# A change to a kernel

A Trainium2 kernel in raw Bass. Each change is traced through the code before it is run; then its result is given, and at the end why.

## The inputs

From the reference program:

~~~python
D_MODEL = 1024
BATCH = 1
SEQ = 256
DEPTH = 1
PLE_DIM = 256
MLA_HEADS = 8
QK_NOPE_DIM = 64
QK_ROPE_DIM = 32
V_HEAD_DIM = 64
Q_LORA_RANK = 384
KV_LORA_RANK = 256
ROPE_THETA = 10000.0
Q_BLOCK = 128
CONV_CHANNELS = 512
CONV_WIDTH = 31
MLA_WIDTH = MLA_HEADS * V_HEAD_DIM
D_MIX = MLA_WIDTH + CONV_CHANNELS
IN_PROJ_DIM = Q_LORA_RANK + KV_LORA_RANK + QK_ROPE_DIM + 2 * CONV_CHANNELS
D_FF = 2816
FFN_CONV_WIDTH = 3
NORM_EPS = 1e-6
DEPTH_2 = 2
CHUNK = 64
N_META = 16
DIFF_HEADS = 4
DIFF_HEAD_DIM = 64
DIFF_V_DIM = 2 * DIFF_HEAD_DIM
FOX_HEADS = 8
FOX_HEAD_DIM = 64
DIFF_QK_W = DIFF_HEADS * 2 * DIFF_HEAD_DIM
DIFF_V_W = DIFF_HEADS * DIFF_V_DIM
FOX_W = FOX_HEADS * FOX_HEAD_DIM
EVEN_IN_W = 2 * DIFF_QK_W + DIFF_V_W + 3 * FOX_W + FOX_HEADS
EVEN_MIX_W = DIFF_V_W + FOX_W
RET_HEADS = 4
RET_QK_DIM = D_MODEL // RET_HEADS
RET_V_DIM = 2 * RET_QK_DIM
RET_QK_W = RET_HEADS * RET_QK_DIM
RET_V_W = RET_HEADS * RET_V_DIM
RET_IN_W = 2 * RET_QK_W + 2 * RET_V_W
def setup_inputs(seed=0):
    out = dict(first_inputs(seed))
    for name, value in second_inputs(seed + 1).items():
        if name != "x":
            out[name + "_2"] = value
    return out
def setup_inputs(seed=0):
    import zlib
    import numpy as np
    out = dict(_drawn_inputs(seed))
    spreads = {}
    factors = {'g_q_a': 4.571,
     'g_kv_a': 3.035,
     'conv_b': 3.192,
     'conv_ln_b': 17.382,
     'ffn_dw_b': 8.0,
     'g_ple': 3.215,
     'diff_lambda_2': 5.55,
     'diff_subln_g_2': 35.53,
     'conv_ln_g': 2.726}
    for name, (base, spread) in spreads.items():
        noise = np.random.default_rng([zlib.crc32(name.encode()), seed]).standard_normal(out[name].shape)
        drawn = base * np.exp(spread * noise) if base else spread * noise
        out[name] = __import__('jax').numpy.asarray(drawn.astype(out[name].dtype))
    for name, factor in factors.items():
        out[name] = (out[name] * factor).astype(out[name].dtype)
    return out
~~~

## The kernel

This version passes the check below. Parts that the changes do not touch are left out, as marked.

~~~python
from contextlib import ExitStack
import numpy as np
import concourse.bass as bass
from concourse import mybir
F32 = mybir.dt.float32
F32R = mybir.dt.float32r
I32 = mybir.dt.int32
ALU = mybir.AluOpType
ACT = mybir.ActivationFunctionType
P = 128
D = 1024
KD = D // P
N1 = 256
# ... lines 14 to 19 left out
CT = CONV_C // P
# ... lines 21 to 71 left out
OUTS = [i for i, (t, d, h, m) in enumerate(UNITS) if not d or m == 1]
ORDER = {i: n for n, i in enumerate(OUTS)}
# ... lines 74 to 127 left out
def build(nc, a, out):
    with ExitStack() as ctx:
# ... lines 130 to 150 left out
        acc1 = sb("acc1", [P, N2])
        acc2 = sb("acc2", [P, N2])
# ... lines 153 to 163 left out
        ones = sb("ones", [P, P])
# ... lines 165 to 215 left out
        cv = m1("cv", [P, CT, N1])
# ... lines 217 to 243 left out
        f0h, f0l = (nc.alloc_sbuf_tensor_at(name, [P, FT2, XS], F32R, offset=f0_at + 4 * n * FT2 * XS)[:, :, 0:N2]
                    for n, name in enumerate(("f0h", "f0l")))
# ... lines 246 to 267 left out
        rsum = (acc1, acc2)
# ... lines 269 to 289 left out
        spread, moments = acc1[:, 0:48].rearrange("p (t n) -> p t n", t=2), acc1[:, 64:68].rearrange("p (t n) -> p t n", t=2)
        log_var, inv_dev = (acc2[:, 2 * n:2 * n + 2] for n in range(2))
# ... lines 292 to 295 left out
        ps_all = ctx.enter_context(nc.psum_tensor("ps", [P, 8, 512], F32))
        ps = [ps_all[:, b, :] for b in range(8)]
# ... lines 298 to 310 left out
        dve_chain, act_chain = sem("dve_chain"), sem("act_chain")
# ... lines 312 to 316 left out
        taps_landed, conv_acc, c_mid = [sem("taps_landed0"), sem("taps_landed1")], sem("conv_acc"), sem("c_mid")
        conv_out, csq_ready, cstat_ready, cvar_ready, cnorm_ready = sem("conv_out"), sem("csq_ready"), sem("cstat_ready"), sem("cvar_ready"), sem("cnorm_ready")
# ... lines 319 to 376 left out
        def _(sp):
# ... lines 378 to 397 left out
            def deep(name, w, depth):
# ... lines 399 to 401 left out
                def turn(i):
                    for u in range(2):
                        for j, kt in enumerate(kts):
# ... lines 405 to 472 left out
            for j, col in enumerate((0, 512, 768)):
# ... lines 474 to 476 left out
            for j, col in enumerate([0, 256, 512, 768, 1024, 1280, 1536, 1792, 2048, 2304, 2560, 2816]):
# ... lines 478 to 486 left out
            deep("ret_out", a["ret_w_out_2"][0], 16)
            loop("ffn_up1", 16, a["ffn_w1_2"][1], KD)
            for j in range(16):
                c, q = C0["ffn_down1"] + j, j % 8
                columns(c, c % 2, a["ffn_w2_2"][1][4 * q * P:(4 * q + 4) * P, :], 4, 512 * (j // 8), 512)
            def store(t, cols):
                sp.dma_start(out[0, P * t:P * t + P, cols], tok[:, t, cols]).then_inc(stored, 16)
            for n, (t, cols) in enumerate(((0, HALF_B), (0, HALF_A), (1, HALF_A), (1, HALF_B))):
                sp.wait_ge(out_ready, n + 1)
                store(t, cols)
            sp.wait_ge(stored, 64)
        @block.gpsimd
        def _(pool):
            nc.gpsimd.memset(ones[:], 1.0).then_inc(set_up, 1)
            nc.gpsimd.memset(ones_row[:], 1.0).then_inc(set_up, 1)
            nc.gpsimd.memset(eps[:, 0:1], EPS1).then_inc(set_up, 1)
            nc.gpsimd.memset(eps[:, 1:2], LN_EPS).then_inc(set_up, 1)
            nc.gpsimd.memset(eps[:, 2:3], 1.0).then_inc(set_up, 1)
            nc.gpsimd.memset(conv_in[:, :, 0:TAPS - 1], 0.0).then_inc(set_up, 1)
            nc.gpsimd.memset(conv_in[:, :, TAPS - 1 + N1:], 0.0).then_inc(set_up, 1)
            nc.gpsimd.memset(cw_rows[:, :, TG - 1, :], 0.0).then_inc(set_up, 1)
            def sums(n, values=None, cols=slice(0, N1), step=1):
                for k in range(0, SUMMED[n], step):
                    pool.wait_ge(sq_ready, KD * n + k + 1)
                    if k == 0:
                        wait(pool, stat_ready, n)
                        if values is not None:
                            nc.gpsimd.tensor_copy(acc1[:, cols], values[:, k, cols])
                        nc.gpsimd.tensor_copy(acc2[:, cols], sq[:, k % 2, cols]).then_inc(acc_ready, 1)
                    else:
                        pool.wait_ge(acc_ready, ACC0[n] + k)
                        if values is not None:
                            nc.gpsimd.tensor_tensor(acc1[:, cols], acc1[:, cols], values[:, k, cols], ALU.add)
                        nc.gpsimd.tensor_tensor(acc2[:, cols], acc2[:, cols], sq[:, k % 2, cols], ALU.add).then_inc(acc_ready, 1)
            sums(S_X)
            pool.dma_start(eye[:], a["c_eye"]).then_inc(const_in, 16)
            pool.dma_start(mask1[:], a["c_mask1"]).then_inc(const_in, 16)
            for m in range(CT):
                pool.wait_ge(g_sig, m + 1)
                nc.gpsimd.tensor_tensor(conv_in[:, m, TAPS - 1:TAPS - 1 + N1], ta[:, m % 2, 0:N1], ra[:, m % 2, 0:N1], ALU.mult)\
                    .then_inc(conv_in_ready, 1)
            pool.wait_ge(conv_in_ready, CT)
            pool.wait_ge(krope_mul, 1)
            nc.gpsimd.tensor_copy(kt_[NOPE:P, :, :], rope_t[NOPE:P, 0, :].unsqueeze(1).broadcast_to([P - NOPE, HEADS, N1])).then_inc(krope_ready, 1)
            pool.wait_ge(krope_ready, 1)
            pool.wait_ge(csq_ready, 2)
            pool.wait_ge(conv_out, 2)
            nc.gpsimd.tensor_tensor(acc1[:, 0:N1], cv[:, 0, :], cv[:, 1, :], ALU.add)
            nc.gpsimd.tensor_tensor(acc2[:, 0:N1], sq6[:, 0, :], sq6[:, 1, :], ALU.add).then_inc(conv_acc, 1)
            pool.wait_ge(csq_ready, 3)
            pool.wait_ge(conv_out, 3)
# ... lines 538 to 547 stand in the diff
            pool.wait_ge(mm_done, CHUNK_END[c - 2])
            pool.wait_ge(w_hi_ready, 2 * c)
            for s in range(2):
                nc.gpsimd.tensor_copy(w_half(whi, c, s), raw_half(raw, c, s)).then_inc(w_hi_ready, 1)
            pool.wait_ge(cnorm_ready, 1)
            for m in range(CT):
                nc.gpsimd.tensor_tensor(cv[:, m, :], cv[:, m, :], mu[:, 0:N1], ALU.subtract).then_inc(c_mid, 1)
            pool.wait_ge(cnorm_ready, 2)
            for m in (2, 3):
                pool.wait_ge(c_mid, CT)
                nc.gpsimd.tensor_tensor(cv[:, m, :], cv[:, m, :], musq[:, 0:N1], ALU.mult).then_inc(c_mid, 1)
            for m in range(CT):
                pool.wait_ge(c_hi, m + 1)
                nc.gpsimd.tensor_tensor(x1l[:, 4 + m, :], sq6[:, m, :], f32(x1h[:, 4 + m, :]), ALU.subtract).then_inc(c_ready, 1)
            pool.dma_start(f_bias[:], a["even_f_bias_2"].rearrange("a b -> b a")).then_inc(gates_in, 16)
            pool.dma_start(wf[:], a["even_w_in_2"][0].rearrange("(k p) n -> p k n", p=P)[:, :, 3072:3080]).then_inc(gates_in, 16)
            sums(S_MIX)
            sums(S_PRE, step=2)
            def gated(i):
                for u in range(2):
                    m = 2 * i + u
                    pool.wait_ge(ge_ready, m + 1)
                    wait(pool, f_ready, m - 1)
                    nc.gpsimd.tensor_tensor(fa[:, u, 0:N1], ra[:, 2 + u, 0:N1], ta[:, u, 0:N1], ALU.mult).then_inc(f_mul, 1)
                    if u == 1 or not is_first(i):
                        gated_low(m - 1, 1 - u)
            def gated_low(m, u):
                pool.wait_ge(f_hi, m + 1)
                nc.gpsimd.tensor_tensor(f1l[:, at(m), :], fa[:, u, 0:N1], f32(f1h[:, at(m), :]), ALU.subtract).then_inc(f_ready, 1)
            repeat(pool, FT // 2, gated)
            gated_low(FT - 1, (FT - 1) % 2)
            sums(S_E)
            sums(S_FFN)
            def alibi_of(hd, done):
                pool.wait_ge(mm_done, done)
                pool.dma_start(alibi[:, hd], a["c_alibi"][:, hd]).then_inc(const_in, 16)
            alibi_of(0, E0["ple_gate"] + 1)
            pool.wait_ge(near_in, 48)
            for t in (0, 2):
                nc.gpsimd.memset(ve[64:P, t, :], 0.0).then_inc(rows_set, 1)
            pool.wait_ge(rows_set, 2)
            nc.gpsimd.tensor_tensor(sel[:, :], ident[:, 0:8], ident[:, 32:40], ALU.add).then_inc(rows_set, 1)
            pool.wait_ge(rows_set, 3)
            for n0 in range(0, N2, P):
                ins = nc.gpsimd.tensor_scalar(fgs[:, n0:min(n0 + P, N2)], ones[:, 0:min(P, N2 - n0)], 0.0, None, ALU.mult)
            ins.then_inc(rows_set, 1)
            alibi_of(1, E0["ple_gate"] + 3)
            alibi_of(2, E0["ple_gate"] + 4)
            pool.wait_ge(h_ready, 2 * KD)
            pool.wait_ge(rows_set, 4)
            nc.gpsimd.memset(e_mem[64:P, 4 * N2:4 * N2 + 6 * P], 0.0).then_inc(rows_set, 1)
# ... lines 599 to 666 left out
            for hd in range(RH):
                for q in range(1, 4):
# ... lines 669 to 671 left out
                    nc.gpsimd.tensor_tensor(rsum[hd % 2][:, LAST], rsum[hd % 2][:, LAST], rsq[:, n % 2, LAST], ALU.add).then_inc(rsum_ready, 1)
# ... lines 673 to 680 left out
            for n, name in enumerate(("ln_g_2", "ln_b_2")):
# ... lines 682 to 684 left out
        def _(act):
# ... lines 686 to 744 left out
            def raw_columns(j):
                for n, name in enumerate(("ln_g_2", "ln_b_2")):
# ... lines 747 to 780 left out
            for j, width in enumerate((QLORA, KVLORA)):
# ... lines 782 to 793 left out
            for m in range(CT):
                if m >= 2:
                    split_rope_at(C0["q"] + m - 2, 3 * 4, QHEAD, 2 * 4)
                act.wait_ge(g_scaled, m + 1)
                wait(act, conv_in_ready, m - 1)
                A(ra[:, m % 2, 0:N1], tb[:, m % 2, 0:N1], ACT.Sigmoid).then_inc(g_sig, 1)
            act.wait_ge(pt_done, 1)
            A(ph[:, :, :], ps[5][:, :].rearrange("p (k n) -> p k n", k=2), ACT.Copy).then_inc(p_hi, 1)
            for j in range(4):
                act.wait_ge(mm_done, E0["q"] + j + 1)
                A(qt[0:NOPE, 2 * j:2 * j + 2, :], both("q", j)[0:NOPE], ACT.Copy).then_inc(q_ready, 1)
                if j == 1:
                    split_heads_at(C0["kv"])
            for j in range(2):
                act.wait_ge(mm_done, E0["kv"] + j + 1)
                for m in range(2):
                    ins = A(kt_[0:NOPE, 4 * j + m:4 * j + 4:2, :], both("kv", j)[NOPE * m:NOPE * m + NOPE], ACT.Copy)
                ins.then_inc(k_ready, 1)
            nc.scalar.preload_act_table_set("natural_log_exp_and_others")
            act.wait_ge(mm_done, E0["kv"] + 3)
            for t in range(2):
                A(v1[:, t, :], ps[2 * ((P0["kv"] + 2) % 2) + t][:, :], ACT.Copy).then_inc(v_ready, 1)
            def conv_square(m):
                act.wait_ge(conv_out, m + 1)
                A(sq6[:, m, :], cv[:, m, :], ACT.Square).then_inc(csq_ready, 1)
            for i in range(LOOP1):
                if T1_LAG <= i < 16 + T1_LAG:
                    u = i - T1_LAG
                    n = UNITS1[u][0] + 1
                    act.wait_ge(t_done, u + 1)
                    wait(act, pv_done, u - 1)
                    A(pt1[:, u % 2, 0:n, :], ps[TURNED[u % 2]][:, 0:n * P].rearrange("p (k n) -> p k n", k=n), ACT.Copy).then_inc(pT_ready, 1)
                if i < 16:
                    w = P * (UNITS1[i][0] + 1)
                    act.wait_ge(max_ready, i + 1)
                    wait(act, t_done, i - 3)
                    A(p1[:, i % 4, 0:w], s1[:, i % 2, 0:w], ACT.Exp, bias=small[:, i, 1:2], scale=-1.0,
                      accum_out=small[:, i, 2:3]).then_inc(p_exp, 1)
                for m in range(CT):
                    if i == taps_done(m):
                        conv_square(m)
                if i in PLE_HI_AT:
                    split_aside(C0["ple"], pw_hi, PLE_HI_AT.index(i))
                if i in MIX_HI_AT:
                    split_at(C0["mix_out"], (MIX_HI_AT.index(i),))
                if i == CSTAT_AT + 1:
                    act.wait_ge(cstat_ready, 1)
                    link(A(mu[:, 0:N1], ps[6][:, 0:N1], ACT.Copy, scale=1.0 / CONV_C))
                    A(musq[:, 0:N1], mu[:, 0:N1], ACT.Square).then_inc(cnorm_ready, 1)
                if i == CSTAT_AT + 3:
# ... lines 844 to 850 stand in the diff
                    first, last, t = O_TILES[n]
                    act.wait_ge(ot1_done, n + 1)
                    A(x1h[:, first:last, P * t:P * t + P], ps[O_BANK[n]][:, P * first:P * last].rearrange("p (k n) -> p k n", n=P), ACT.Copy).then_inc(o_hi, 1)
                if i in (18, 19):
                    pair = ((0, 1), (2, 3))[i - 18]
                    for m in pair:
                        act.wait_ge(cn_ready, m + 1) if m < 2 else act.wait_ge(c_mid, CT + m - 1)
                        A(sq6[:, m, :], cv[:, m, :], ACT.Silu, bias=c2("conv_ln_b", m), scale=c2("conv_ln_g", m)).then_inc(silu_ready, 1)
                    for m in pair:
                        act.wait_ge(silu_ready, m + 1)
                        A(x1h[:, 4 + m, :], sq6[:, m, :], ACT.Copy).then_inc(c_hi, 1)
            nc.scalar.preload_act_table_set("natural_log_exp_and_others")
            act.wait_ge(w_hi_ready, 2 * (C0["mix_out"] + 2))
            def e_out(j):
                act.wait_ge(mm_done, E0["ple"] + j + 1)
                for m in range(2):
                    ins = A(e[:, 2 * j + m, :], ps[e_bank(j) + m][:, 0:N1], ACT.Copy)
                ins.then_inc(e_late, 1)
            for j in range(4):
                if j == 2:
                    split_aside(C0["gate_up"], fw_hi, 0)
                    split_aside(C0["gate_up"], fw_hi, 1)
                elif j < 2:
                    split_at(C0["mix_out"] + j + 2)
                for m in range(2):
                    if j < 3:
                        squares(S_MIX, 2 * j + m, y[:, 2 * j + m, 0:N1])
                    else:
                        squares(S_MIX, 2 * j + m, ps[2 * ((P0["mix_out"] + j) % 2) + m][:, 0:N1], done=E0["mix_out"] + 4)
            split_at(C0["gate_up"] + 1)
            rms(S_MIX)
            e_out(1)
            e_out(2)
            for k in range(KD):
                act.wait_ge(tile_ready, TILES[S_PRE] + k + 1)
                A(x1h[:, k, :], h[:, k, META:], ACT.Copy, scale=c1("g_ffn_pre", k)).then_inc(xh_ready, 1)
                squares(S_PRE, k, h[:, k, META:])
                if k == 0:
                    e_out(3)
                if k in (3, 5):
                    c = C0["gate_up"] + 2
                    split_hi(c % 2, c // 2, CHUNK_END[C0["mix_out"] + 2], (k // 2 - 1,))
            rms(S_PRE)
            nc.scalar.preload_act_table(ACT.Gelu_apprx_tanh)
            def gelu_at(m, u):
                act.wait_ge(taps_ready, m + 1)
                A(ra[:, 2 + u, 0:N1], tb[:, u, 0:N1], ACT.Gelu_apprx_tanh, bias=col2[:, at(3 * FT + m)]).then_inc(ge_ready, 1)
            def gated_high(m, u):
                act.wait_ge(f_mul, m + 1)
                A(f1h[:, at(m), :], fa[:, u, 0:N1], ACT.Copy).then_inc(f_hi, 1)
# ... lines 901 to 1036 left out
            for c in range(8):
                for k, i in enumerate(WITH[c]):
# ... lines 1039 to 1156 left out
        def _(dve):
# ... lines 1158 to 1223 left out
            def angle():
# ... lines 1225 to 1227 left out
                link(V.tensor_scalar(ang[R, 1, :], ang[R, 0, :], turn[R, 1:2], turn[R, 2:3], ALU.mult, ALU.add))
                link(V.tensor_scalar(ang[R, 1, :], ang[R, 1, :], magic, None, ALU.add))
                link(V.tensor_scalar(ang[R, 1, :], ang[R, 1, :], magic, None, ALU.subtract))
            def angle_rest():
                link(V.scalar_tensor_tensor(ang[R, 2, :], ang[R, 1, :], -p_1, ang[R, 0, :], ALU.mult, ALU.add))
                link(V.scalar_tensor_tensor(ang[R, 2, :], ang[R, 1, :], -p_2, ang[R, 2, :], ALU.mult, ALU.add))
                link(V.scalar_tensor_tensor(ang[R, 2, :], ang[R, 1, :], -p_3, ang[R, 2, :], ALU.mult, ALU.add))
                link(V.tensor_scalar(ang[R, 2, :], ang[R, 2, :], turn[R, 3:4], turn[R, 4:5], ALU.add, ALU.min))
                V.tensor_scalar(ang[R, 2, :], ang[R, 2, :], -3.1415925, None, ALU.max).then_inc(ang_ready, 1)
            def columns_out():
# ... lines 1238 to 1241 left out
                for j in range(2):
                    V.tensor_tensor_reduce(var[0:1, 64 * j:64 * j + 64], lam_rows[:, 128 * j:128 * j + 64], lam_rows[:, 128 * j + 64:128 * j + 128],
                                           1.0, 0.0, ALU.mult, ALU.add, lam_s[:, j:j + 1]).then_inc(lam_sum, 1)
# ... lines 1245 to 1288 left out
                query_rope(0)
            conv_input(3, first_rope)
            def tap_columns(m):
                shape = [P, TG * TS, 32]
                V.tensor_tensor(diag[m], eye[:, :].unsqueeze(1).broadcast_to(shape),
                                cw[:, TG * TS * m:TG * TS * (m + 1)].unsqueeze(2).broadcast_to(shape), ALU.mult).then_inc(diag_ready, 1)
            for j in range(1, 4):
                query_rope(j)
                if j == 1:
                    split_heads_at(C0["kv"])
            dve.wait_ge(p_hi, 1)
            V.tensor_tensor(pl[:, :, :], ps[5][:, :].rearrange("p (k n) -> p k n", k=2), f32(ph[:, :, :]), ALU.subtract).then_inc(p_ready, 1)
            link(V.tensor_tensor(rope_t[R, 0, :], qkv[R, 5, :], trig, ALU.mult))
            V.tensor_copy(rope_t[NOPE:QHEAD, 1, :], rope_t[QHEAD:P, 0, :])
            link(V.tensor_copy(rope_t[QHEAD:P, 1, :], rope_t[NOPE:QHEAD, 0, :]))
            V.tensor_tensor(rope_t[R, 0, :], rope_t[R, 0, :], rope_t[R, 1, :], ALU.add).then_inc(krope_mul, 1)
            dve.wait_ge(lam_exp, 1)
            link(V.tensor_tensor(lam_s[:, 5:6], lam_s[:, 2:3], lam_s[:, 3:4], ALU.subtract))
            V.tensor_scalar(lam_s[:, 4:5], lam_s[:, 5:6], LAM_INIT, None, ALU.add).then_inc(lam_one, 1)
            dve.wait_ge(const_in, 32)
            for m in range(CT):
                tap_columns(m)
            def conv_evac(m):
                dve.wait_ge(conv_pe, m + 1)
                V.tensor_scalar(cv[:, m, :], ps[7 - m % 2][:, 0:N1], c2("conv_b", m), None, ALU.add).then_inc(conv_out, 1)
            for i in range(LOOP1):
                if i < 16:
                    w = P * (UNITS1[i][0] + 1)
                    dve.wait_ge(s_done, i + 1)
                    wait(dve, p_exp, i - 1)
                    V.tensor_tensor_reduce(s1[:, i % 2, 0:w], ps[SCORES[i % 2]][:, 0:w], mask1[:, N1 - w:N1], -SC1, 3.0e38,
                                           ALU.add, ALU.min, small[:, i, 1:2]).then_inc(max_ready, 1)
                for m in range(CT):
                    if i == taps_done(m):
                        conv_evac(m)
                if 1 <= i < 17:
                    u = i - 1
                    dve.wait_ge(p_exp, u + 1)
                    V.reciprocal(small[:, u, 3:4], small[:, u, 2:3]).then_inc(p_sum, 1)
                if N1_LAG <= i < 16 + N1_LAG:
                    u = i - N1_LAG
                    t, hd = UNITS1[u]
                    dve.wait_ge(pv_done, u + 1)
                    dve.wait_ge(p_sum, u + 1)
                    V.tensor_scalar(o_tok[:, t, VDIM * hd:VDIM * hd + VDIM], ps[2 + u % 2][:, 0:VDIM], small[:, u, 3:4], None,
                                    ALU.mult).then_inc(o_norm, 1)
                if i in PLE_LO_AT:
                    split_aside(C0["ple"], pw_hi, pw_lo, (PLE_LO_AT.index(i),))
                if i in MIX_LO_AT:
                    n = MIX_LO_AT.index(i)
                    split_at(C0["mix_out"] + n // 2, (n % 2,))
                if i == CSTAT_AT + 2:
                    dve.wait_ge(cnorm_ready, 1)
                    V.scalar_tensor_tensor(var[:, 0:N1], ps[6][:, N1:2 * N1], 1.0 / CONV_C, musq[:, 0:N1], ALU.mult, ALU.subtract).then_inc(cvar_ready, 1)
                if i in (CSTAT_AT + 4, CSTAT_AT + 6):
                    dve.wait_ge(cnorm_ready, 2)
                    m = (i - CSTAT_AT - 4) // 2
                    dve.wait_ge(c_mid, m + 1)
                    V.tensor_tensor(cv[:, m, :], cv[:, m, :], musq[:, 0:N1], ALU.mult).then_inc(cn_ready, 1)
                if i == FIRST_E_AT[-1] + 1:
                    dve.wait_ge(e_first, 1)
                    V.tensor_copy(e[:, 0:2, :], ps[6][:, :].rearrange("p (k n) -> p k n", k=2)).then_inc(e_copied, 1)
                if i in LO1_AT:
                    n = LO1_AT.index(i)
                    first, last, t = O_TILES[n]
                    dve.wait_ge(o_hi, n + 1)
                    lo, hi = (x[:, first:last, P * t:P * t + P] for x in (x1l, x1h))
                    V.tensor_tensor(lo, ps[O_BANK[n]][:, P * first:P * last].rearrange("p (k n) -> p k n", n=P), f32(hi), ALU.subtract).then_inc(o_ready, 1)
            split_at(C0["mix_out"] + 1, (1,))
            def post_norm(n, gain, done, signal, posts, between=None):
                base, gain_in, x0 = done
                dve.wait_ge(rstd_ready, n + 1)
                for k in range(KD + 1):
                    if between is not None:
                        between(k)
                    if k < KD:
                        if k >= 2:
                            dve.wait_ge(signal, base + k - 1)
                        V.scalar_tensor_tensor(ta[:, k % 2, 0:N1], y[:, k, 0:N1], c1(gain, k), rstd[:, n % 3, 0:N1],
                                               ALU.mult, ALU.mult).then_inc(post_ready, 1)
                    if k >= 1:
                        x_low(x0, k - 1, h[:, k - 1, META:], gain_in and c1(gain_in, k - 1))
                    if k < KD:
                        dve.wait_ge(post_ready, posts + k + 1)
                        V.tensor_tensor(h[:, k, META:], h[:, k, META:], ta[:, k % 2, 0:N1], ALU.add).then_inc(signal, 1)
            for j in range(4):
                dve.wait_ge(mm_done, E0["mix_out"] + j + 1)
                for m in range(2):
                    if j == 3:
                        dve.wait_ge(sq_ready, KD * S_MIX + 2 * j + m + 1)
                    V.tensor_copy(y[:, 2 * j + m, 0:N1], ps[2 * ((P0["mix_out"] + j) % 2) + m][:, 0:N1]).then_inc(tile_ready, 1)
                if j == 1:
                    dve.wait_ge(lam_done, 1)
                    link(V.tensor_scalar(neg_lam[:, :], ps[4][:, 0:1], -1.0, None, ALU.mult))
                if j < 3:
                    split_at(C0["mix_out"] + j + 2)
            V.memset(gt[:, :, 0:2], 0.0)
            split_at(C0["gate_up"] + 1, (0,))
            split_at(C0["gate_up"] + 1, (1,))
            post_norm(S_MIX, "g_mix_post", (TILES[S_PRE], "g_ffn_pre", X_FFN), tile_ready, 0)
            split_at(C0["gate_up"] + 2)
            r_pre = rstd[:, S_PRE % 3, 0:N1]
            dve.wait_ge(rstd_ready, S_PRE + 1)
            def gate_up(i):
                for u in range(2):
                    m = 2 * i + u
# ... lines 1395 to 1404 left out
                    V.scalar_tensor_tensor(fa[:, 2 + u, 0:N1], gt[:, u, 1:1 + N1], col2[:, at(FT + m)], ra[:, u, 0:N1],
                                           ALU.mult, ALU.add).then_inc(t1_ready, 1)
                    dve.wait_ge(t1_ready, m + 1)
                    V.scalar_tensor_tensor(tb[:, u, 0:N1], gt[:, u, 2:2 + N1], col2[:, at(2 * FT + m)], fa[:, 2 + u, 0:N1],
                                           ALU.mult, ALU.add).then_inc(taps_ready, 1)
# ... lines 1410 to 1438 left out
            def residual(n, name, per, j, x0, cols):
                def columns(i):
                    if i > 0:
                        return
                    if j < 3:
                        dve.wait_ge(gb_hi, j + 1)
                        for c, gain in enumerate(("ln_g_2", "ln_b_2")):
# ... lines 1446 to 1449 left out
                def put(k, bank):
                    V.scalar_tensor_tensor(y[:, k, cols], h[:, k, cols], ALPHA, bank[:, 0:size(cols)], ALU.mult, ALU.add).then_inc(tile_ready, 1)
# ... lines 1452 to 1458 left out
            for j in range(4):
                for k in (2 * j, 2 * j + 1):
# ... lines 1461 to 1463 left out
                    V.tensor_tensor(h[:, k, META:], h[:, k, META:], ta[:, k % 2, 0:N1], ALU.add).then_inc(h_ready, 1)
# ... lines 1465 to 1486 left out
            V.tensor_scalar(fg[:, 0, :], ps[7][0:8, 0:N2], f_bias[:, 0:1], None, ALU.add).then_inc(fz_ready, 1)
            def forget_gates(i):
                if i == GATES + 1:
                    dve.wait_ge(fl_ready, 1)
                    link(V.scalar_tensor_tensor(fg[:, 1, :], fg[:, 0, :], 0.0, fg[:, 3, :], ALU.min, ALU.subtract))
                    link(V.tensor_tensor_scan(fg[:, 2, :], ones_row[:, :], fg[:, 1, :], 0.0, ALU.mult, ALU.add))
# ... lines 1493 to 1497 left out
            def even_unit(i):
                forget_gates(i)
                diff_norm(i - NORM)
                if i < len(UNITS):
# ... lines 1502 to 1506 left out
                    V.tensor_tensor_reduce(s2[0:n, i % 2, 0:w], ps[score_bank(i)][0:n, 0:w], mask, -SC2, 3.0e38,
                                           ALU.add, ALU.min, small[0:n, i, 1:2]).then_inc(u_max, 1)
                if 1 <= i <= len(UNITS):
# ... lines 1510 to 1515 left out
                    if diff and m == 1:
                        link(V.tensor_tensor(inv, inv, neg_lam[0:n, :], ALU.mult))
                        dve.wait_ge(u_alone, ORDER[u] + 1)
                        V.scalar_tensor_tensor(pu, pu, inv, p2[(u - 1) % P2][0:n, 0:w], ALU.mult, ALU.add).then_inc(u_pn, 1)
# ... lines 1520 to 1537 left out
            def even_value_tiles(c):
                v = VALUE_CHUNKS.index(c)
                dve.wait_ge(even_v_turned, v + 1)
                for t, (q0, n) in enumerate(TOK):
                    V.tensor_copy(ve[0:n, t, 256 * v:256 * v + 256], ps[2 * (c % 2) + t // 2][0:n, 256 * (t % 2):256 * (t % 2) + 256]).then_inc(ve_ready, 1)
            for c in range(8):
                for k, i in enumerate(WITH[c]):
# ... lines 1545 to 1563 left out
            def layer_apply(n, j, k, cols):
                V.tensor_tensor(y[:, at(k), cols], y[:, at(k), cols], mu[:, cols], ALU.add).then_inc(sub_ready, 1)
                dve.wait_ge(sub_ready, KD * j + k + 1)
                V.tensor_tensor(y[:, at(k), cols], y[:, at(k), cols], rstd[:, n % 3, cols], ALU.mult).then_inc(norm_ready, 1)
            def raw_tiles(event, bank, slot, n, done, used, cols):
# ... lines 1569 to 1571 left out
                for m in range(2):
                    V.scalar_tensor_tensor(ta[:, m, cols], mu[:, cols], ps[bank + m][:, w:w + 1], ps[bank + m][:, 0:w], ALU.mult, ALU.add).then_inc(raw_sub, 1)
# ... lines 1574 to 1669 left out
            def token_rows(t, cols):
                half = cols.start // 512
                b, c0 = 2 * ((P0["ffn_down1"] + half) % 2) + t, cols.start % 512
                return V.scalar_tensor_tensor(tok[:, t, cols], tok[:, t, cols], ALPHA, ps[b][:, c0:c0 + size(cols)], ALU.mult, ALU.add)
# ... lines 1674 to 1677 left out
            def scaled(t, cols):
                V.scalar_tensor_tensor(tok[:, t, cols], tok[:, t, cols], inv_dev[:, t:t + 1], gains[:, 1, cols], ALU.mult, ALU.add).then_inc(out_ready, 1)
# ... lines 1680 to 1707 left out
            link(V.tensor_tensor(tok[:, 1, B_LAST], tok[:, 1, B_LAST], ps[4][:, 0:256], ALU.add))
# ... lines 1709 to 1716 left out
        def _(pe):
            T = nc.tensor
            rows_x, rows_q, rows_o, rows_e, rows_r, rows_f = (xh, xl), (qxh, qxl), (xoh, xol), (xeh, xel), (xrh, xrl), (f0h, f0l)
            rows_x1, rows_f1, rows_g1 = (x1h, x1l), (f1h, f1l), (g1h, g1l)
            def three(dst, w, x, first, last):
                T.matmul(dst, w[0], x[0], start=first, stop=False)
                T.matmul(dst, w[0], x[1], start=False, stop=False)
                return T.matmul(dst, w[1], x[0], start=False, stop=last)
# ... lines 1725 to 1727 left out
            def product(c, slot, outs, x, at_x, cols, kt=KD, k0=0, first=True, last=True, ready=None, order=None, half_at=None, beside=None):
                order = order or range(kt)
                halves = 0
                for n, k in enumerate(order):
# ... lines 1732 to 1761 left out
            def outputs_deep(name, n, at_x, x, depth, ready, behind=None):
                kts = [min(8, depth - 8 * j) for j in range((depth + 7) // 8)]
                for i in range(0, 2):
                    for u in range(2):
                        pe.wait_ge(tile_ready, TILES[n] + 4 * i + 2 * u - 2)
                        for q, kt in enumerate(kts):
# ... lines 1768 to 1772 left out
            def stat(n, cols=None):
# ... lines 1774 to 1776 left out
                sums = [(ps[5], acc1, lambda k: y[:, k, cols])] if cols is not None else []
                sums.append((ps[4], acc2, lambda k: sq[:, k % 2, at_x]))
                for bank, total, _ in sums:
                    ins = T.matmul(bank[:, 0:size(at_x)], ones[:, :], total[:, at_x], start=True, stop=not rest)
                for k in rest:
                    pe.wait_ge(sq_ready, KD * n + k + 1)
                    for bank, _, tiles in sums:
                        ins = T.matmul(bank[:, 0:size(at_x)], ones[:, :], tiles(k), start=False, stop=k == KD - 1)
                ins.then_inc(stat_ready, 1)
            TOK1 = slice(0, N1)
            def warm(n, bank=3):
                for _ in range(n):
                    T.matmul(ps[bank][:, 0:P], ones[:, :], ones[:, :], start=True, stop=True)
# ... lines 1790 to 1792 left out
            T.transpose(ps[0][:, 0:KD], g_rows[:, :], ident[0:KD, 0:KD]).then_inc(cols_t, 1)
            for k in range(KD):
# ... lines 1795 to 1797 left out
                for t in range(2):
                    ins = T.transpose(ps[4 + k % 4][:, P * t:P * t + P], xt[:, t, P * k:P * k + P], ident[:, :])
# ... lines 1800 to 1802 left out
            def others():
                pe.wait_ge(small_in, 16 * (len(ROWS2) + len(ROWS1) + 6))
                T.transpose(ps[7][:, 0:R2N], rows2[:, :], ident[0:R2N, 0:R2N])
                T.transpose(ps[7][:, 2 * P:2 * P + R1N], rows1[:, :], ident[0:R1N, 0:R1N])
                for m in range(CT):
                    for g in range(TG):
                        at0 = P + TS * (TG * m + g)
                        ins = T.transpose(ps[7][:, at0:at0 + TS], cw_rows[:, TG * m + g, :, :].rearrange("i j c -> i (j c)"), ident[0:TS, 0:TS])
                ins.then_inc(cols_t, 1)
                for k in range(KD):
                    ins = T.transpose(ps[5][:, META * k:META * k + META], meta_rows[:, P * k:P * k + P], ident[0:META, 0:META])
                ins.then_inc(meta_done, 1)
            def late_rows():
                pe.wait_ge(pos_in, 48)
                pe.wait_ge(meta_ready, 1)
                for kt in range(2):
                    for t in range(2):
                        ins = T.transpose(ps[5][:, N1 * kt + P * t:N1 * kt + P * t + P], pt[:, t, P * kt:P * kt + P], ident[:, :])
# ... lines 1821 to 1837 left out
            for m in range(CT):
                pe.wait_ge(qkv_ready, 4 + 2 * m) if m < 2 else pe.wait_ge(g_scaled, m - 1)
                product(C0["conv_in"] + m, (C0["conv_in"] + m) % 2, pair("conv_in", m, N1), rows_x1, TOK1, 256).then_inc(mm_done, 1)
                if m == 0:
                    pe.wait_ge(cols_ready, 3)
                    for t in range(5):
                        j, n = (0, t) if t < 3 else (1, t - 3)
                        pe.wait_ge(sq6_ready, t + 1)
                        ins = T.matmul(ps[6 + j][:, 0:N1], ones[:, :], sq6[:, t, :], start=n == 0, stop=n == (2, 1)[j])
# ... lines 1847 to 1858 left out
            def conv_taps(first, last):
                for n in range(first, min(CT * TS, last)):
# ... lines 1861 to 1866 left out
                    for g in range(TG):
                        ins = T.matmul(ps[7 - m % 2][32 * g:32 * g + 32, 0:N1], diag[m][:, TS * g + i, :], taps_in[:, m, g, TG * i:TG * i + N1],
# ... lines 1869 to 1880 left out
                        ins = three(dst, tile(c, D * k + 2 * P * j + col, P), [v[:, 3 + k, TOK1] for v in rows_q], k == 0, k == 1)
                ins.then_inc(mm_done, 1)
            pe.wait_ge(k_ready, 1)
            b = 2 * ((P0["kv"] + 2) % 2)
            for t in range(2):
                for k in range(2):
                    wv = tile(c, D * k + HEADS * NOPE, HEADS * VDIM)
                    xv = [v[:, 3 + k, P * t:P * t + P] for v in rows_q]
                    ins = three(ps[b + t][:, :], xv, wv, k == 0, k == 1)
            ins.then_inc(mm_done, 1)
            pe.wait_ge(lrstd_ready, 2)
            conv_taps(0, TAPS_BEFORE)
            pe.wait_ge(k_ready, 2)
            pe.wait_ge(krope_ready, 1)
            pe.wait_ge(q_ready, 4)
            pe.wait_ge(qrope_ready, 4)
            def scores(i):
                t, hd = UNITS1[i]
                wait(pe, max_ready, i - 1)
                T.matmul(ps[SCORES[i % 2]][:, 0:P * (t + 1)], qt[:, hd, P * t:P * t + P], kt_[:, hd, 0:P * (t + 1)],
                         start=True, stop=True).then_inc(s_done, 1)
            def mixed(k):
                pe.wait_ge(o_ready, 2 + k // 2) if k < 4 else pe.wait_ge(c_ready, k - 3)
            def mix(j, *tiles, first=False, last=False):
                c = C0["mix_out"] + j
                return product(c, c % 2, pair("mix_out", j, N1), rows_x1, TOK1, 256, kt=len(tiles), order=tiles, first=first, last=last, ready=mixed)
            pe.wait_ge(p_ready, 1)
            def e_product(j, dst, m, ks=(0, 1)):
                w0 = N1 * j + P * m
                for k in ks:
                    ins = three(dst, (pw_hi[:, D * k + w0:D * k + w0 + P], pw_lo[:, D * k + w0:D * k + w0 + P]), (ph[:, k, :], pl[:, k, :]), k == 0, k == 1)
                return ins
            scores(0)
            for i in range(LOOP1):
                if i + 1 < 16:
                    scores(i + 1)
                if T1_LAG <= i < 16 + T1_LAG:
                    u = i - T1_LAG
                    pe.wait_ge(p_exp, u + 1)
                    pe.wait_ge(v_ready, 2)
                    wait(pe, pT_ready, u - 1)
                    for b in range(UNITS1[u][0] + 1):
                        ins = T.transpose(ps[TURNED[u % 2]][:, P * b:P * b + P], p1[:, u % 4, P * b:P * b + P], ident[:, :])
                    ins.then_inc(t_done, 1)
                if V1_LAG <= i < 16 + V1_LAG:
                    u = i - V1_LAG
                    t, hd = UNITS1[u]
                    pe.wait_ge(pT_ready, u + 1)
                    wait(pe, o_norm, u - 1)
                    for b in range(t + 1):
                        ins = T.matmul(ps[2 + u % 2][:, 0:VDIM], pt1[:, u % 2, b, :], v1[:, b, VDIM * hd:VDIM * hd + VDIM],
# ... lines 1932 to 1940 stand in the diff
                if i in FIRST_E_AT:
                    n = FIRST_E_AT.index(i)
                    if n == 0:
                        pe.wait_ge(cvar_ready, 1)
                        pe.wait_ge(w_lo_ready, 2 * (C0["ple"] + 1))
                    ins = e_product(0, ps[6][:, N1 * (n // 2):N1 * (n // 2) + N1], n // 2, (n % 2,))
                    if n == 3:
                        ins.then_inc(e_first, 1)
                if i == 18:
                    pe.wait_ge(max_ready, 16)
                    mix(0, 0, 1, first=True)
                if i in TURN1_AT:
                    n = TURN1_AT.index(i)
                    first, last, t = O_TILES[n]
                    pe.wait_ge(o_norm, O_NEED[n])
                    pe.wait_ge(conv_out, CT)
                    wait(pe, o_ready, n)
                    for k in range(first, last):
                        ins = T.transpose(ps[O_BANK[n]][:, P * k:P * k + P], o_tok[:, t, P * k:P * k + P], ident[:, :])
                    ins.then_inc(ot1_done, 1)
            mix(1, 0, 1, first=True)
            mix(0, 2, 3)
            mix(1, 2, 3)
            mix(0, 4, 5, 6, 7, last=True).then_inc(mm_done, 1)
            mix(1, 4, 5, 6, 7, last=True).then_inc(mm_done, 1)
            pe.wait_ge(meta_ready, 1)
            pe.wait_ge(lam_one, 1)
            pe.wait_ge(pT_ready, 16)
            T.matmul(ps[4][:, 0:1], ones[0:1, :], lam_s[:, 4:5], start=True, stop=True).then_inc(lam_done, 1)
            c = C0["mix_out"]
            for j in (2, 3):
                pe.wait_ge(tile_ready, TILES[S_MIX] + 2 * j - 2)
                product(c + j, (c + j) % 2, pair("mix_out", j, N1), rows_x1, TOK1, 256).then_inc(mm_done, 1)
            pe.wait_ge(e_copied, 1)
            for j in range(1, 4):
                pe.wait_ge(tile_ready, TILES[S_MIX] + 4 + 2 * j) if j < 3 else pe.wait_ge(o_ready, 3)
                for m in range(2):
                    ins = e_product(j, ps[e_bank(j) + m][:, 0:N1], m)
                ins.then_inc(mm_done, 2 if j == 1 else 1)
                if j == 1:
                    stat(S_MIX)
            def slot_tile(c):
                return lambda at0: tile(c, at0, P)
            def two_chunks(name, weights, ready, free, beside=None):
                c = C0[name]
                def step(u, k):
                    if name == "ple_gate" and u == 1:
                        pe.wait_ge(gate_lo, 1)
                    elif k % 4 == 0:
                        pe.wait_ge(w_lo_ready, 2 * (c + u) + 1 + k // 4)
                    for dst, col, _ in pair(name, u, N1):
                        ins = three(dst, weights[u](256 * k + col), [v[:, k, TOK1] for v in rows_x1], k == 0, k == KD - 1)
# ... lines 1993 to 2004 left out
            def pre_stat(k):
# ... lines 2006 to 2009 left out
                T.matmul(ps[4][:, 0:N1], ones[:, :], sq[:, k % 2, TOK1], start=k == 1, stop=False).then_inc(acc_ready, 1)
                if k == KD - 1:
                    T.matmul(ps[4][:, 0:N1], ones[:, :], acc2[:, TOK1], start=False, stop=True).then_inc(stat_ready, 1)
# ... lines 2013 to 2024 left out
            for j in range(4):
                pe.wait_ge(gv_scaled, FT - 1 + j) if j < 2 else pe.wait_ge(tile_ready, TILES[S_FFN] + 2 * j - 2)
                for q, kt in enumerate(kts):
# ... lines 2028 to 2047 left out
            for k in range(KD):
                ins = T.matmul(ps[7][0:8, 0:N2], wf[:, k, :], h[:, k, :], start=k == 0, stop=k == KD - 1)
            ins.then_inc(fb_done, 1)
            def scores(i):
# ... lines 2052 to 2065 left out
                T.matmul(s, qs[:, unit, q0:q0 + n], ks[:, unit, 0:w], start=True, stop=False)
                ins = T.matmul(s, ql(unit)[:, q0:q0 + n], ks[:, unit, 0:w], start=False, stop=diff)
                if not diff:
                    ins = T.matmul(s, sel[:, hd:hd + 1].broadcast_to([P, n]), fgs[:, 0:w], start=False, stop=True)
                ins.then_inc(u_s_done, 1)
            def even_unit(i):
# ... lines 2072 to 2078 left out
                if i >= T_LAG and i - T_LAG in ORDER:
# ... lines 2080 to 2085 left out
                    for b in range(t + 1):
                        k0, kn = TOK[b]
                        ins = T.transpose(ps[6 + o % 2][0:kn, P * b:P * b + rows], p2[(i - T_LAG) % P2][0:rows, k0:k0 + kn], ident[0:rows, 0:rows])
                    ins.then_inc(u_t_done, 1)
                if i >= V_LAG and i - V_LAG in ORDER:
# ... lines 2091 to 2100 left out
                    for b in range(t + 1):
                        ins = T.matmul(dst, ve[:, b, v0:v0 + P], pt2[o % PT2][:, b, 0:nq], start=b == 0, stop=b == t)
                    ins.then_inc(u_pv, 1)
                hd = i - NORM - 1
                if 0 <= hd < 4:
# ... lines 2106 to 2109 left out
                    T.matmul(ps[1][:, 0:N2], ones[:, :], oasq[:, hd, :], start=True, stop=True).then_inc(oastat, 1)
            def even_value_turn(c):
                v = VALUE_CHUNKS.index(c)
                pe.wait_ge(even_v_out, 2 * v + 2)
                for m in range(2):
                    for t, (q0, n) in enumerate(TOK):
                        ins = T.transpose(ps[2 * (c % 2) + t // 2][0:n, 256 * (t % 2) + P * m:256 * (t % 2) + P * m + P], tb[:, m, q0:q0 + n], ident[:, :])
# ... lines 2117 to 2121 left out
            for c in range(8):
# ... lines 2123 to 2125 left out
                for n, ins in enumerate(qkv_products(chunk, chunk % 2, 2 * (c % 2), rows_e)):
                    if n + 1 == steps:
                        ins.then_inc(mm_done, 1)
                    for k, i in enumerate(WITH[c]):
# ... lines 2130 to 2159 left out
            def value_turn(j, u):
                pe.wait_ge(vt_ready, 2 * j + 2)
                wait(pe, rv_ready, 3 * (j - 1) + 1)
                for m in range(2):
                    for t, (q0, n, _) in enumerate(KEYS):
                        ins = T.transpose(ps[4 + 2 * u + t // 2][0:n, 256 * (t % 2) + P * m:256 * (t % 2) + P * m + P],
# ... lines 2166 to 2184 left out
            def ret_scores(hd):
                for st in range(3):
# ... lines 2187 to 2189 left out
                    for kt in range(2):
                        ins = T.matmul(ps[4 + u % 2][0:sn, tq:N2], rqk[:, hd, 2 + kt, t0:t0 + sn], rqk[:, hd, kt, tq:N2], start=kt == 0, stop=kt == 1)
                    ins.then_inc(rs_done, 1)
            def ret_stat(hd):
                pe.wait_ge(rsum_ready, 3 * hd + 3)
                wait(pe, r_rstd_ready, hd - 1)
                T.matmul(ps[RSTAT[hd]][:, 0:N1], ones[:, :], rsum[hd % 2][:, LAST], start=True, stop=True).then_inc(rstat, 1)
            ret_scores(0)
            value_turn(7, 1)
            for hd in range(RH):
# ... lines 2200 to 2204 left out
                for q in range(4):
                    n = 4 * hd + q
                    wait(pe, ro_ready, n - 1)
                    for st in range(3):
                        _, sn, t0 = KEYS[st]
                        ins = T.matmul(ps[6 + n % 2][:, t0 - META:N1], rv[:, st, RV * hd + P * q:RV * hd + P * q + P], rs[:, hd % 2, st, t0:N2],
# ... lines 2211 to 2221 left out
            def h_turn():
                pe.wait_ge(hn_ready, 3 * KD)
                for t in range(2):
                    for k in range(KD):
                        ins = T.transpose(ps[4 + 2 * t + k // 4][:, P * (k % 4):P * (k % 4) + P], h[:, k, META + P * t:META + P * t + P], ident[:, :])
                ins.then_inc(h_turned, 1)
            def last_down(j, k, tokens, c0=0, cols=512, apart=None):
                kt, half = 4 * (j % 8) + k, j // 8
                w = tile(C0["ffn_down1"] + j, 512 * k + c0, cols)
                for t in tokens:
# ... lines 2232 to 2235 left out
                    T.matmul(dst, f1h[:, kt, at_t], w[0], start=first, stop=False)
                    T.matmul(dst, f1l[:, kt, at_t], w[0], start=False, stop=False)
                    ins = T.matmul(dst, f1h[:, kt, at_t], w[1], start=False, stop=kt == FT2 - 1)
# ... lines 2239 to 2267 left out
def constants():
# ... lines 2269 to 2275 left out
    for t, (q0, n) in enumerate(TOK):
# ... lines 2277 to 2282 left out
    for t, (k0, n, first) in enumerate(KEYS):
# ... lines 2284 to 2308 left out
~~~

## The check

Each version is built for the chip and then run in the instruction-level simulator with its race detector on. The run must end, and the outputs must be finite and agree with the reference within bounds. A version can fail by a data race, a semaphore race, a deadlock, NaN or inf, wrong values, a read of memory that it has not written, or a refusal by the build. The simulator fills memory that was never written with NaN and refuses most reads of bytes that still belong to an earlier tile. The race detector takes semaphore waits and drains, with what follows from them, as order. Queue order serves between TensorE's matmuls and transposes, except in the row-tile case below; on another engine it does not order a compute instruction's write after an earlier compute instruction's read, whatever the distance. It also counts as data races, when nothing orders them, two engines on one PSUM bank and 32-partition quadrant, reads included; two matmuls from different row tiles of one tiling mode into one bank and quadrant; and two Pool instructions in which different Q7 cores both read or both write the same 16 partitions, the cores being counted from each operand's start partition. A wait on an engine's compute instruction covers its earlier compute instructions. Most reads of SBUF or PSUM bytes last written under another tensor's name are refused, padding included.

## Change 1, to the kernel above

~~~diff
--- before.py
+++ after.py
@@ -538,10 +538,10 @@
             pool.wait_ge(conv_acc, 1)
             nc.gpsimd.tensor_tensor(acc1[:, 0:N1], acc1[:, 0:N1], cv[:, 2, :], ALU.add)
             nc.gpsimd.tensor_tensor(acc2[:, 0:N1], acc2[:, 0:N1], sq6[:, 2, :], ALU.add).then_inc(conv_acc, 1)
-            pool.wait_ge(csq_ready, 4)
             pool.wait_ge(conv_out, 4)
             pool.wait_ge(conv_acc, 2)
-            nc.gpsimd.tensor_tensor(acc1[:, 0:N1], acc1[:, 0:N1], cv[:, 3, :], ALU.add)
+            nc.gpsimd.tensor_tensor(acc1[:, 0:N1], acc1[:, 0:N1], cv[:, 3, :], ALU.add).then_inc(conv_acc, 1)
+            pool.wait_ge(csq_ready, 4)
             nc.gpsimd.tensor_tensor(acc2[:, 0:N1], acc2[:, 0:N1], sq6[:, 3, :], ALU.add).then_inc(conv_acc, 1)
             c = C0["mix_out"] + 1
             pool.wait_ge(raw_landed[c % 2], 32 * (c // 2 + 1))
@@ -844,7 +844,7 @@
                     act.wait_ge(cvar_ready, 1)
                     link(A(lnv[:, 0:N1], var[:, 0:N1], ACT.Ln, bias=eps[:, 0:1]))
                     A(musq[:, 0:N1], lnv[:, 0:N1], ACT.Exp, scale=-0.5).then_inc(cnorm_ready, 1)
-                if i == 16:
+                if i == 17:
                     nc.scalar.preload_act_table(ACT.Silu)
                 if i in HI1_AT:
                     n = HI1_AT.index(i)
@@ -1932,9 +1932,9 @@
                                        start=b == 0, stop=b == t)
                     ins.then_inc(pv_done, 1)
                 if i == CSTAT_AT + 1:
-                    pe.wait_ge(conv_acc, 3)
-                    for n0, x in ((0, acc1), (N1, acc2)):
-                        ins = T.matmul(ps[6][:, n0:n0 + N1], ones[:, :], x[:, 0:N1], start=True, stop=True)
+                    for n, x in enumerate((acc1, acc2)):
+                        pe.wait_ge(conv_acc, 3 + n)
+                        ins = T.matmul(ps[6][:, N1 * n:N1 * n + N1], ones[:, :], x[:, 0:N1], start=True, stop=True)
                     ins.then_inc(cstat_ready, 1)
                 if i % 2 == 0:
                     conv_taps(TAPS_BEFORE + TAPS_BESIDE * i, TAPS_BEFORE + TAPS_BESIDE * (i + 2))
~~~

### Trace

1. The hunks in order.
 - Pool, conv statistics: `pool.wait_ge(csq_ready, 4)` moves below the third add into `acc1`; that add gains `.then_inc(conv_acc, 1)`, so `conv_acc` ends at 4 instead of 3.
 - Act: `preload_act_table(ACT.Silu)` moves from `i == 16` to `i == 17`.
 - PE: at `i == CSTAT_AT + 1` one wait for `conv_acc` 3 becomes two waits, 3 before the `acc1` matmul and 4 before the `acc2` matmul; bank 6 columns 0:256 and 256:512 stay.

2. `conv_acc` by count. Pool increments: the pair for tiles 0 and 1 gives 1 (on the `acc2` add), the pair for tile 2 gives 2, the `acc1` add of tile 3 gives 3, the `acc2` add of tile 3 gives 4. Waiters printed: Pool at 1, Pool at 2, PE at 3 and 4. Only Pool increments it, in the printed lines.

3. Can value 3 be reached by the wrong instruction? The `acc1` add of tile 3 stands after `pool.wait_ge(conv_acc, 2)`. The `acc2` add of tile 3 is issued after it on the same engine with only `csq_ready` 4 between. A wait on an engine's compute instruction covers its earlier compute instructions, and the GpSimd queue is strict FIFO. The two increments come from one engine in order, so 3 means the `acc1` add; each core starts N+1 after its own share of N, and completion needs all eight. The final `acc2` instruction cannot complete first.

4. Does the `acc2` add see its own earlier result? It reads `acc2` written by the tile 2 add, whose increment to 2 was waited on before the `acc1` add. It reads `sq6[:, 3, :]`, written by Act under `csq_ready`; `conv_square(3)` gives the fourth increment, and the wait for 4 stands directly ahead. `cv[:, 3, :]` is covered by `conv_out` 4, still ahead of the `acc1` add.

5. Did anything lean on the moved `csq_ready` wait? The `acc1` add reads only `acc1` and `cv`; Act reads `cv[:, 3, :]` too, and two reads do not conflict. Later `cv` writes by Pool stand behind `cnorm_ready` 1 and the moved wait, which is still before them. That order holds.

6. Two consecutive Pool instructions: the `acc1` add and the `acc2` add both cover partitions 0–127, all operands starting at partition 0. The core split is identical, so no two different cores touch the same 16 partitions. Their outputs differ in buffer.

7. PE side. First trip, n=0: wait 3, matmul of `acc1` into `ps[6][:, 0:256]` with `start=True, stop=True`. n=1: wait 4, matmul of `acc2` into `ps[6][:, 256:512]`. The name `n` is reassigned; is an older `n` read afterwards? `FIRST_E_AT` and `TURN1_AT` blocks each assign `n` themselves. `ins` is the second matmul, and carries `cstat_ready`. The second `start` clears bits over the bank, not data, and neither matmul accumulates afterwards, so the first half stays.

8. Who else reads or writes bank 6 at that time? Between the two matmuls PE may now stall on `conv_acc` 4. Act reads `ps[6]` after `cstat_ready` 1; DVE reads it after `cnorm_ready` 1. The earlier use of bank 6 by `conv_taps` (banks 7 and 6 for m) is evacuated by `conv_evac`, counted in `conv_out`. Tile 3 is in `ps[7 - 1]`, bank 6; the `acc1` add waits `conv_out` 4, so `conv_acc` 3 implies bank 6 was evacuated. This closes the question for the first matmul, the one that relied on it.

9. Deadlock: PE at `CSTAT_AT + 1` waits for `conv_acc` 4, which needs `csq_ready` 4 from `conv_square(3)`, at `taps_done(3)` in Act's loop. Before the change the PE wait for 3 needed the same event. The set of prerequisites at that trip is unchanged, and nothing PE issues between the matmuls feeds Pool or Act. No new cycle.

10. Later reuse of `acc1` and `acc2`: `sums(S_MIX)` writes `acc2` at k=0 after `wait(pool, stat_ready, n)` and after Pool passed `cnorm_ready` 1, which Act signals after `cstat_ready`. That increment is on the second matmul, and matmuls complete in program order, so both reads are finished.

11. Act's preload. Does a function run with the wrong table? `Ln` and `Exp` at `CSTAT_AT + 3`, and the softmax `Exp` for i < 16, last at i = 15. `Silu` first runs at i = 18. At i = 17 the load precedes it. If `CSTAT_AT + 3` is 16, Ln and Exp at 16 keep their set; if it is 17, the preload follows them in the body. `CSTAT_AT` is not printed. The Trainium skill states a load is placed before every activation that needs one, so only time is at stake; Copy and Square appear as filler in sets.

12. Weighing. The riskiest access is PE reading `acc1` at `conv_acc` 3 while Pool still adds to `acc2`; `.then_inc(conv_acc, 1)` on the final `acc1` add and `3 + n` close it. No stale constant shows in the printed lines. The forecast is a pass.

Verdict before the run: it passes the check (chance of passing: 92 in 100).

### Result

The version passed the check. It also gave the right result on a Trainium2 chip.

## Why change 1 passed

A near version failed with a data race:

~~~text
PsumBankConflict: PSUM bank conflict (core 0): Activation READ(ps) and the earlier PE WRITE(ps) both use PSUM bank 6, partitions 0-31, and nothing orders them: the earlier instruction is PE instruction #692 and engine Activation is only synchronized with PE instructions through #691.
Prior Instruction I-7376 :  PE Matmult wait:S[conv_acc]>=4 out=[dt.float32@ps_set+3328:[[4096, 128], [1, 256]]] in=[dt.float32@acc2_set:[[272, 128], [1, 256]], dt.float32@ones_set:[[128, 128], [1, 128]]] start_tensor_calc=True stop_tensor_calc=True tile_size=(128, 128) tile_position=(0, 0)  update:S[cstat_ready]++1
[cut]
~~~

From that version to this one:

~~~diff
--- before.py
+++ after.py
@@ -1340,5 +1340,4 @@
                 if i == CSTAT_AT + 2:
                     dve.wait_ge(cnorm_ready, 1)
-                    dve.wait_ge(cstat_ready, 2)
                     V.scalar_tensor_tensor(var[:, 0:N1], ps[6][:, N1:2 * N1], 1.0 / CONV_C, musq[:, 0:N1], ALU.mult, ALU.subtract).then_inc(cvar_ready, 1)
                 if i in (CSTAT_AT + 4, CSTAT_AT + 6):
@@ -1936,5 +1935,6 @@
                     for n, x in enumerate((acc1, acc2)):
                         pe.wait_ge(conv_acc, 3 + n)
-                        T.matmul(ps[6][:, N1 * n:N1 * n + N1], ones[:, :], x[:, 0:N1], start=True, stop=True).then_inc(cstat_ready, 1)
+                        ins = T.matmul(ps[6][:, N1 * n:N1 * n + N1], ones[:, :], x[:, 0:N1], start=True, stop=True)
+                    ins.then_inc(cstat_ready, 1)
                 if i % 2 == 0:
                     conv_taps(TAPS_BEFORE + TAPS_BESIDE * i, TAPS_BEFORE + TAPS_BESIDE * (i + 2))
~~~

The tight place is PSUM bank 6, `ps[6]`. PE writes two halves there: columns 0:256 from `acc1` at `conv_acc` 3, then columns 256:512 from `acc2` at `conv_acc` 4. The second matmul can now start well after the first, because its wait needs the last `sq6` sum. Act's copy into `mu` reads only the first half, `ps[6][:, 0:N1]`, after `act.wait_ge(cstat_ready, 1)`.

The deciding rule is in the check and the PSUM page: two engines on one bank and quadrant conflict even at disjoint columns, reads included. `ins.then_inc(cstat_ready, 1)` stands outside the loop, so the only increment rides on the second matmul. A wait on an engine's compute instruction covers its earlier compute instructions, so value 1 means both writes are finished. DVE's read of the second half follows through `cnorm_ready`.

The near version put `.then_inc(cstat_ready, 1)` on each matmul. Value 1 then covered only the first. The message names PE #692, waiting `S[conv_acc]>=4` and writing `ps_set+3328` (6 × 512 + 256), against an Activation read ordered only through #691. The reader is likely the copy into `mu`; the message does not print that instruction.

`acc1` itself is safe: its last add carries the third `conv_acc` increment.

The trace in hindsight. The forecast was right. Steps 7 and 8 decided it: `cstat_ready` is carried by the second matmul, and Act reads bank 6 only after it. Step 12 named the read of `acc1` at `conv_acc` 3 as the riskiest access, while the near run points to Act's read of bank 6 beside the second matmul; the increment closing that one was already named in step 7. Step 11 left `CSTAT_AT` open, and its word that Square is filler in sets goes beyond the skill page, which lists relu, copy, identity and abs. The correct chip result shows that the moved `Silu` preload did no harm.

To carry over. When a wait is split so that two matmuls into one PSUM bank run at different times, check that the increment releasing another engine's access to that bank sits on the last matmul, even if that engine touches only the first one's columns.
